# A change to a kernel

A Trainium2 kernel in Tile. Each change is traced through the code before it is run; then its result is given, and at the end why.

## The reference

~~~python
import math
import jax, jax.numpy as jnp
from jax import lax
import numpy as np
D_MODEL = 1024
BATCH = 1
SEQ = 1024
DEPTH = 2
N_A_LAYERS = DEPTH // 2
N_B_LAYERS = DEPTH - N_A_LAYERS
CONV_WIDTH = 31
N_HEADS = 16
N_KV_HEADS = 4
HEAD_DIM = 64
Q_PER_KV = N_HEADS // N_KV_HEADS
WINDOW = 128
BLOCK = 128
ROPE_DIM = HEAD_DIM // 4
ROPE_THETA = 500000.0
D_FF = 4 * D_MODEL
PLE_DIM = 256
DEEPNORM_ALPHA = (2 * DEPTH) ** 0.25
DEEPNORM_BETA = (8 * DEPTH) ** -0.25
LN_EPS = 1e-5
kernel_name = "yoco_conformer_swa_sink_deepnorm"
def layer_norm(x, g, b):
    xf = x.astype(jnp.float32)
    mu = jnp.mean(xf, axis=-1, keepdims=True)
    var = jnp.mean(jnp.square(xf - mu), axis=-1, keepdims=True)
    y = (xf - mu) * lax.rsqrt(var + LN_EPS)
    return (y * g.astype(jnp.float32) + b.astype(jnp.float32)).astype(x.dtype)
def rope_tables(seq_len):
    pos = jnp.arange(seq_len, dtype=jnp.float32)
    inv_freq = ROPE_THETA ** (-jnp.arange(0, ROPE_DIM, 2, dtype=jnp.float32) / ROPE_DIM)
    ang = pos[:, None] * inv_freq[None, :]
    return jnp.cos(ang)[:, None, :], jnp.sin(ang)[:, None, :]
def partial_rope(t, cos, sin):
    half = ROPE_DIM // 2
    x1 = t[..., :half].astype(jnp.float32)
    x2 = t[..., half:ROPE_DIM].astype(jnp.float32)
    rot = jnp.concatenate([x1 * cos - x2 * sin, x2 * cos + x1 * sin], axis=-1).astype(t.dtype)
    return jnp.concatenate([rot, t[..., ROPE_DIM:]], axis=-1)
def conformer_conv(x, w_in, b_in, w_dw, b_dw, ln_g, ln_b, w_out, b_out):
    h = x @ w_in + b_in
    a, gate = jnp.split(h, 2, axis=-1)
    h = a * jax.nn.sigmoid(gate)
    h = lax.conv_general_dilated(
        h, w_dw[:, None, :], window_strides=(1,), padding=[(CONV_WIDTH - 1, 0)],
        dimension_numbers=("NWC", "WIO", "NWC"), feature_group_count=D_MODEL) + b_dw
    h = jax.nn.silu(layer_norm(h, ln_g, ln_b))
    return h @ w_out + b_out
def shared_banded_kv(x, w_k, w_v, cos, sin):
    B, T, _ = x.shape
    nb = T // BLOCK
    k = partial_rope((x @ w_k).reshape(B, T, N_KV_HEADS, HEAD_DIM), cos, sin)
    v = (x @ w_v).reshape(B, T, N_KV_HEADS, HEAD_DIM)
    def band(t):
        tb = t.reshape(B, nb, BLOCK, N_KV_HEADS, HEAD_DIM)
        prev = jnp.pad(tb, ((0, 0), (1, 0), (0, 0), (0, 0), (0, 0)))[:, :-1]
        return jnp.concatenate([prev, tb], axis=2)
    return band(k), band(v)
def band_mask(nb):
    n = jnp.arange(nb)[:, None, None]
    a = jnp.arange(BLOCK)[None, :, None]
    s = jnp.arange(2 * BLOCK)[None, None, :]
    qpos = n * BLOCK + a
    kpos = (n - 1) * BLOCK + s
    rel = qpos - kpos
    return (kpos >= 0) & (rel >= 0) & (rel < WINDOW)
def swa_sink_attention(x, w_q, sinks, w_o, kk, vv, cos, sin):
    B, T, _ = x.shape
    nb = T // BLOCK
    q = partial_rope((x @ w_q).reshape(B, T, N_HEADS, HEAD_DIM), cos, sin)
    q = q.reshape(B, nb, BLOCK, N_KV_HEADS, Q_PER_KV, HEAD_DIM)
    scores = jnp.einsum("bnqkgd,bnskd->bnkgqs", q, kk,
                        preferred_element_type=jnp.float32) * (1.0 / math.sqrt(HEAD_DIM))
    mask = band_mask(nb)[None, :, None, None]
    scores = jnp.where(mask, scores, -jnp.inf)
    sink = sinks.astype(jnp.float32).reshape(1, 1, N_KV_HEADS, Q_PER_KV, 1, 1)
    lse = jnp.logaddexp(jax.nn.logsumexp(scores, axis=-1, keepdims=True), sink)
    probs = jnp.exp(scores - lse).astype(vv.dtype)
    out = jnp.einsum("bnkgqs,bnskd->bnqkgd", probs, vv)
    return out.reshape(B, T, N_HEADS * HEAD_DIM) @ w_o
def sq_relu_mlp(x, w_up, w_down):
    return jnp.square(jax.nn.relu(x @ w_up)) @ w_down
def setup_inputs(seed: int = 0) -> dict:
    key = jax.random.key(seed)
    ks = jax.random.split(key, 32)
    f32 = jnp.float32
    def nrm(k, shape, scale):
        return jax.random.normal(k, shape, f32) * scale
    def gain(k, shape):
        return 1.0 + 0.02 * jax.random.normal(k, shape, f32)
    D = D_MODEL
    HD = N_HEADS * HEAD_DIM
    KVD = N_KV_HEADS * HEAD_DIM
    return {
        "x": nrm(ks[0], (BATCH, SEQ, D), 1.0),
        "p": nrm(ks[1], (DEPTH, BATCH, SEQ, PLE_DIM), 1.0),
        "conv_w_in": nrm(ks[2], (N_A_LAYERS, D, 2 * D), D ** -0.5),
        "conv_b_in": nrm(ks[3], (N_A_LAYERS, 2 * D), 0.02),
        "conv_w_dw": nrm(ks[4], (N_A_LAYERS, CONV_WIDTH, D), CONV_WIDTH ** -0.5),
        "conv_b_dw": nrm(ks[5], (N_A_LAYERS, D), 0.02),
        "conv_ln_g": gain(ks[6], (N_A_LAYERS, D)),
        "conv_ln_b": nrm(ks[7], (N_A_LAYERS, D), 0.02),
        "conv_w_out": nrm(ks[8], (N_A_LAYERS, D, D), D ** -0.5 * DEEPNORM_BETA),
        "conv_b_out": nrm(ks[9], (N_A_LAYERS, D), 0.02),
        "kv_w_k": nrm(ks[10], (D, KVD), D ** -0.5),
        "kv_w_v": nrm(ks[11], (D, KVD), D ** -0.5),
        "attn_w_q": nrm(ks[12], (N_B_LAYERS, D, HD), D ** -0.5),
        "attn_sinks": nrm(ks[13], (N_B_LAYERS, N_HEADS), 0.5),
        "attn_w_o": nrm(ks[14], (N_B_LAYERS, HD, D), HD ** -0.5 * DEEPNORM_BETA),
        "mix_ln_g": gain(ks[15], (DEPTH, D)),
        "mix_ln_b": nrm(ks[16], (DEPTH, D), 0.02),
        "mlp_w_up": nrm(ks[17], (DEPTH, D, D_FF), D ** -0.5),
        "mlp_w_down": nrm(ks[18], (DEPTH, D_FF, D), D_FF ** -0.5 * DEEPNORM_BETA),
        "mlp_ln_g": gain(ks[19], (DEPTH, D)),
        "mlp_ln_b": nrm(ks[20], (DEPTH, D), 0.02),
        "ple_w_proj": nrm(ks[21], (DEPTH, PLE_DIM, D), PLE_DIM ** -0.5),
        "ple_w_gate": nrm(ks[22], (DEPTH, D, D), D ** -0.5),
    }
def reference(x, p, conv_w_in, conv_b_in, conv_w_dw, conv_b_dw, conv_ln_g, conv_ln_b,
              conv_w_out, conv_b_out, kv_w_k, kv_w_v, attn_w_q, attn_sinks, attn_w_o,
              mix_ln_g, mix_ln_b, mlp_w_up, mlp_w_down, mlp_ln_g, mlp_ln_b,
              ple_w_proj, ple_w_gate):
    T = x.shape[1]
    cos, sin = rope_tables(T)
    kk = vv = None
    for i in range(DEPTH):
        if i < N_A_LAYERS:
            y = conformer_conv(x, conv_w_in[i], conv_b_in[i], conv_w_dw[i], conv_b_dw[i],
                               conv_ln_g[i], conv_ln_b[i], conv_w_out[i], conv_b_out[i])
        else:
            if i == N_A_LAYERS:
                kk, vv = shared_banded_kv(x, kv_w_k, kv_w_v, cos, sin)
            j = i - N_A_LAYERS
            y = swa_sink_attention(x, attn_w_q[j], attn_sinks[j], attn_w_o[j], kk, vv, cos, sin)
        x = layer_norm(DEEPNORM_ALPHA * x + y, mix_ln_g[i], mix_ln_b[i])
        x = layer_norm(DEEPNORM_ALPHA * x + sq_relu_mlp(x, mlp_w_up[i], mlp_w_down[i]),
                       mlp_ln_g[i], mlp_ln_b[i])
        x = x + (p[i] @ ple_w_proj[i]) * jax.nn.sigmoid(x @ ple_w_gate[i])
    return x
_drawn_inputs = setup_inputs
def setup_inputs(seed=0):
    import zlib
    import numpy as np
    out = dict(_drawn_inputs(seed))
    spreads = {}
    factors = {'conv_b_in': 8.0,
     'conv_b_dw': 7.799,
     'conv_ln_g': 8.0,
     'conv_ln_b': 8.0,
     'conv_b_out': 4.578,
     'attn_sinks': 8.0}
    for name, (base, spread) in spreads.items():
        noise = np.random.default_rng([zlib.crc32(name.encode()), seed]).standard_normal(out[name].shape)
        drawn = base * np.exp(spread * noise) if base else spread * noise
        out[name] = __import__('jax').numpy.asarray(drawn.astype(out[name].dtype))
    for name, factor in factors.items():
        out[name] = (out[name] * factor).astype(out[name].dtype)
    return out
~~~

## The kernel

This version passes the check below. Parts that the changes do not touch are left out, as marked.

~~~python
import contextlib
import numpy as np
import concourse.bacc as _bacc
import concourse.bass as bass
import concourse.tile as tile
from concourse import mybir
from concourse.bass_utils import run_bass_kernel_spmd as _run
F32 = mybir.dt.float32
F32R = mybir.dt.float32r
AF = mybir.ActivationFunctionType
ALU = mybir.AluOpType
AXIS = mybir.AxisListType.X
P = 128
T = 1024
D = 1024
KB = D // P
NT = T // P
HT = 512
TAPS = 31
NH = 16
HD = 64
ROPE = 16
THETA = 500000.0
ALPHA = 4.0 ** 0.25
EPS = 1e-5
NFF = 4 * D // P
NEG = -1.0e30
WSLOTS = 5
PH = 4
CG = P // PH // 2
NG = 8
SHIFTS = (TAPS + 2 * PH - 2) // PH
EC = SHIFTS * P
HIST = SHIFTS - 1
U = T // PH
LO = 288
LAG = 5
ZC = 288
WAIT = 250.0
GATE_GROUPS = (
# ... lines 41 to 43 left out
PAIRS = ((0, 1), (2, 3), (4, 5), (6, 7))
MIX_GROUPS = (
    (((0, 1, 2, 3), (4, 5, 6, 7)), PAIRS), (PAIRS, PAIRS),
)
SLOTS = dict(raw=2, wh=WSLOTS, wl=WSLOTS, zz=1, A=9, B=8, X=8, E=4, bo=2, g=4, z=4, t=5, v=1, sm=16,
             ps=6, tr=2, sc=0, pv=0)
LATE = 100
EMBED_BY = 150
MARK = (3, 3)
HEAD, TAIL = (4, 2), 2
NC = 8
DOWN = (0,), (1, 2), (3, 4), (5, 6), (7,)
GRAIN = 64
WARM = 7
EARLY = 2
PLAN = (
# ... lines 60 to 69 left out
CST = 256 + NT * 32 + 2 * NH
SLACK = 900.0
# ... lines 72 to 104 left out
    def __init__(self, tag, shape, dtype, space):
        self.tag, self.shape, self.dtype, self.space = tag, shape, dtype, space
        self.tile = None
        self.slot = None
        self.users = 0
        self.end = 0.0
        self.cells = {}
class View:
    def __init__(self, buf, idx, np_, steps=()):
        self.buf, self.idx, self.parts, self.steps = buf, idx, np_, steps
    @property
    def n(self):
        return int(self.idx.size)
    def __getitem__(self, k):
        if not isinstance(k, tuple):
            k = (k,)
        p = self.parts
        if isinstance(k[0], slice):
            p = len(range(*k[0].indices(p)))
        return View(self.buf, self.idx[k[1:]], p, self.steps + (("get", k),))
    def rearrange(self, pat, **kw):
        return View(self.buf, _np_rearrange(self.idx, pat, kw), self.parts, self.steps + (("rea", pat, kw),))
    def bitcast(self, dt):
        return View(self.buf, self.idx, self.parts, self.steps + (("bit", dt),))
    def scatter(self, f, parts, cols, reps):
        i = np.broadcast_to(self.idx[cols], (reps, len(range(*cols.indices(self.idx.shape[0])))))
        return View(self.buf, i, parts, self.steps + (("fn", f),))
    def unsqueeze(self, ax):
        return View(self.buf, np.expand_dims(self.idx, ax - 1), self.parts, self.steps + (("uns", ax),))
    def to_broadcast(self, shape):
        return View(self.buf, np.broadcast_to(self.idx, shape[1:]), self.parts, self.steps + (("bro", shape),))
    def real(self):
# ... lines 137 to 151 left out
    def cells(self):
        if self.buf.space == bass.MemoryType.PSUM:
            return (0,)
        return sorted(set((self.idx.ravel() // GRAIN).tolist()))
# ... lines 156 to 158 left out
    def __init__(self, rec, eng):
        self.rec, self.eng = rec, eng
    def __getattr__(self, name):
        return lambda *a, **k: self.rec.record(self.eng, name, a, k)
TABLE = {"Sigmoid": 1, "Silu": 2, "Exp": 3}
class Recorder:
    def __init__(self):
        self.ops = []
        self.tags = {}
        self.offset = 0
        self.gate = None
        self.slack = 0.0
        self.tensor, self.vector, self.scalar, self.gpsimd, self.sync = (
            Engine(self, e) for e in ("tensor", "vector", "scalar", "gpsimd", "sync")
        )
        self.either = Engine(self, "either")
    def slots(self, tag, names):
        self.tags[tag] = dict(free=[(0.0, n) for n in names], queue=[])
    def _op(self, eng, name, args, kw):
        o = Op()
        o.eng, o.name, o.args, o.kw = eng, name, args, kw
        o.prio = len(self.ops) + self.offset
        o.deps, o.outs, o.bufs, o.left, o.ready, o.end = {}, [], {}, 0, 0.0, 0.0
        o.num = len(self.ops)
        o.slack = self.slack
        o.alloc = None
        self.ops.append(o)
        return o
    def tile(self, tag, shape, dtype=F32, space="SB"):
        b = Buf(tag, list(shape), dtype, space)
        o = self._op("alloc", "alloc", (), {})
        o.alloc = b
        b.maker = o
        return View(b, np.arange(int(np.prod(shape[1:]))).reshape(shape[1:]), shape[0])
    def move(self, src, dst):
        o = self._op("alloc", "move", (src, dst), {})
        o.alloc = Buf(src, None, None, None)
    def record(self, eng, name, args, kw):
        o = self._op(eng, name, args, kw)
        outs = [v for k, v in kw.items() if k in ("out", "accum_out")]
        if "out" not in kw:
            outs.insert(0, args[0])
        allv = [v for v in list(args) + list(kw.values()) if isinstance(v, View)]
        deps = o.deps
        if self.gate is not None:
            deps[self.gate] = True
        for v in allv:
            w = any(v is x for x in outs)
            b = v.buf
            b.last = o
            if b not in o.bufs:
                o.bufs[b] = True
                b.users += 1
                deps[b.maker] = True
            excl = w or b.space == bass.MemoryType.PSUM
            for c in v.cells():
                st = b.cells.get(c)
# ... lines 216 to 222 left out
                else:
                    st[1].append(o)
        o.outv, o.allv = outs, allv
        o.dur = self.cost(o, outs, allv)
        return o
    @contextlib.contextmanager
    def later(self, by):
        self.offset += by
        yield
        self.offset -= by
    @contextlib.contextmanager
    def after(self, what):
        self.gate = what if isinstance(what, Op) else what.buf.last
        yield
        self.gate = None
    def cost(self, o, outs, allv):
        e, n = o.eng, o.name
        f = outs[0].n if outs and isinstance(outs[0], View) else 1024
        if e == "tensor":
            if n == "transpose":
                return 113.5
            return f * 0.4427
        if n == "dma_start":
            return 880.0 if e == "gpsimd" else 380.0
        if e == "scalar":
            t = 60.0 + f * 0.85
            if n == "activation":
                t += sum(c for k, c in (("bias", 90.0), ("scale", 130.0), ("accum_out", 110.0)) if isinstance(o.kw.get(k), View))
            return t
        if e == "gpsimd":
            if n == "tensor_tensor":
                return 460.0 if o.kw["op"] == ALU.pow else 90.0 + 2.2 * f
            return 160.0 + 1.17 * f
        psum = any(v.buf.space == bass.MemoryType.PSUM for v in allv)
        if n == "tensor_scalar" and not psum:
            return 100.0 + f * 0.69
        if n in ("bn_stats", "tensor_reduce"):
            return 69.0 + 1.042 * allv[-1].n
        if n == "reciprocal":
            return 60.0 + 6.3 * f
        t = 120.0 if isinstance(o.kw.get("scalar"), View) else 70.0
        return t + f * 1.042
    def schedule(self):
        import heapq
        for o in self.ops:
            o.deps.pop(o, None)
            o.left = len(o.deps)
            for x in o.deps:
                x.outs.append(o)
        engs = ("tensor", "vector", "scalar", "gpsimd", "sync")
        held = dict(vector=0.0, gpsimd=0.0)
        def both(o):
            if o.eng == "gpsimd":
                return o.name not in ("memset", "dma_start") and o.outv[0].n > 8
            if o.eng != "vector":
                return False
            if o.name == "tensor_copy":
                src = o.allv
            else:
                src = [v for k, v in o.kw.items() if k in ("in0", "in1") and isinstance(v, View)]
            return len(src) > 1 and not any(v.buf.space == bass.MemoryType.PSUM for v in src)
        free = dict.fromkeys(engs, 0.0)
        fut = {e: [] for e in engs}
# ... lines 286 to 289 left out
        lat = 200.0
        same = dict(vector=127.0, scalar=93.0, gpsimd=100.0)
        def delay(o, x):
            a, b = o.eng, x.eng
            if a in ("alloc", "sync") or b == "alloc":
                return 0.0
            if a == b and x.name != "dma_start":
                return same.get(a, 0.0)
            return 200.0 if a == "tensor" else 260.0 if b == "tensor" else 150.0
        def enable(o):
            if o.eng == "alloc":
                return
            for e in ("vector", "gpsimd") if o.eng == "either" else (o.eng,):
                heapq.heappush(fut[e], (o.ready, o.prio, o.num, o))
        def finish(o, end):
            o.end = end
            order.append(o)
            for x in o.outs:
                r = end + delay(o, x) + (0.0 if o.eng in ("tensor", "alloc") else x.slack)
                if r > x.ready:
                    x.ready = r
# ... lines 311 to 313 left out
            for b in o.bufs:
                b.users -= 1
                b.end = max(b.end, end)
                if b.users == 0 and b.slot is not None:
                    heapq.heappush(self.tags[b.tag]["free"], (b.end + lat, b.slot))
                    serve(b.tag)
        def serve(tag):
# ... lines 321 to 392 left out
    def issue(self, tc, make):
        nc = tc.nc
        with tc.manual_schedule():
            for o in self.schedule():
                if o.eng == "alloc":
                    if o.name == "alloc":
                        o.alloc.tile = make(o.alloc)
                    continue
                a = [v.real() if isinstance(v, View) else v for v in o.args]
                k = {n: v.real() if isinstance(v, View) else v for n, v in o.kw.items()}
                getattr(getattr(nc, o.eng), o.name)(*a, **k)
class Stream:
    def __init__(self, em):
        self.em = em
        self.units = []
        self.tiles = []
        self.head = 0
        self.freed = 0
    def add(self, *aps):
        self.units += aps
    def pump(self):
        while len(self.tiles) < min(len(self.units), self.freed + WSLOTS):
            u = self.units[len(self.tiles)]
            self.tiles.append(u() if callable(u) else self.em.prep(u))
    def get(self, n):
        self.pump()
        assert self.head + n <= len(self.tiles), (self.head, n, len(self.tiles))
        r = self.tiles[self.head : self.head + n]
        self.head += n
        return r
    def done(self, n):
        self.freed += n
        self.pump()
class Emit:
    def __init__(self, tc, d):
        self.tc = tc
        self.nc = Recorder()
        self.d = d
        self.hid_tags = ("A", "X")
    def const(self, name, shape, dt):
        self.nc.slots(name, [name])
        return self.nc.tile(name, shape, dt)
    def sb(self, tag, dt=F32, n=HT):
        return self.nc.tile(tag, (P, n), dt)
    def pair(self, tag, dt=F32):
        if tag != "E":
            return self.sb(tag, dt), self.sb(tag, dt)
        w = self.sb("E", dt, 2 * HT)
        return w[:, 0:HT], w[:, HT : 2 * HT]
    def small(self, n):
        return self.nc.tile("sm", (P, n))
    def ps(self, tag="ps"):
        return self.nc.tile(tag, (P, HT), F32, bass.MemoryType.PSUM)
    def prep(self, ap, blocks=None):
        nc = self.nc
        raw = nc.tile("raw", (P, 1024), F32)
        wh = nc.tile("wh", (P, 1024), F32R)
        wl = nc.tile("wl", (P, 1024), F32R)
# ... lines 451 to 461 left out
    def split(self, src, h, l):
        self.nc.scalar.copy(h, src)
        self.nc.vector.tensor_tensor(out=l, in0=src, in1=h.bitcast(F32), op=ALU.subtract)
    def mm3(self, ps, trip, start=True, stop=True, more=False):
        nc = self.nc
        n = len(trip)
        kw = dict(skip_group_check=True) if more else {}
        for i, (lh, ll, rh, rl) in enumerate(trip):
            nc.tensor.matmul(ps, lh, rh, start=start and i == 0, stop=False, **kw)
            nc.tensor.matmul(ps, lh, rl, start=False, stop=False, **kw)
            nc.tensor.matmul(ps, ll, rh, start=False, stop=stop and i == n - 1, **kw)
# ... lines 473 to 488 left out
    def transpose4(self, srcs, slack=0.0):
        ps = self.ps("tr")
        self.nc.slack = slack
        for j, s in enumerate(srcs):
            self.nc.tensor.transpose(ps[:, j * P : (j + 1) * P], s, self.ident)
        self.nc.slack = 0.0
        return ps
    def blocks(self, a):
        return [a[:, j * P : (j + 1) * P] for j in range(4)]
    def to_xT(self, xt, t):
        for q in range(2):
            pv = self.transpose4(self.blocks(xt[q]), SLACK).rearrange("p (a b) -> p a b", a=4)
            sl = (slice(None), slice(4 * q, 4 * q + 4), slice(t * P, (t + 1) * P))
            self.split(pv, self.xTh[sl], self.xTl[sl])
    def phases_to_xT(self, h):
        nc = self.nc
        for kb in range(KB):
            ps = self.ps("tr")
            pv = ps.rearrange("p (u f) -> p f u", f=PH)
            nc.slack = SLACK
            for f in range(PH):
                nc.tensor.transpose(pv[:, f], self.x[h * PH + f][kb // 4][:, kb % 4 * P : (kb % 4 + 1) * P], self.ident)
            nc.slack = 0.0
            sl = (slice(None), kb, slice(h * HT, (h + 1) * HT))
            self.split(ps, self.xTh[sl], self.xTl[sl])
    def load_row(self, tag, ap):
        r = []
        for q in range(2):
            v = self.sb(tag)
            self.nc.sync.dma_start(v, ap[:, q * HT : (q + 1) * HT].to_broadcast([P, HT]))
            r.append(v)
        return r
    def layer_norm(self, t, gb, spill=None):
# ... lines 522 to 530 left out
        if spill:
            for q in range(2):
                nc.sync.dma_start(spill[t][:, q * HT : (q + 1) * HT], xt[q])
    def xs(self, kb, lo, n):
        return self.xTh[:, kb, lo : lo + n], self.xTl[:, kb, lo : lo + n]
    def tok_group(self, tiles, us, last=False):
# ... lines 537 to 549 left out
    def setup(self):
        nc, d = self.nc, self.d
        self.cc = self.const("cst", (P, CST), F32)[:, 0 : 32 + 64 + CG]
        self.ident = self.const("ident", (P, P), F32)
        self.mhalf = self.const("mhalf", (P, 32), F32)[:, 0:1]
        nc.gpsimd.memset(self.mhalf, -0.5)
        self.xTh = self.const("xTh", (P, KB, T), F32R)
        self.xTl = self.const("xTl", (P, KB, T), F32R)
    def warm_up(self):
        nc = self.nc
        z = self.sb("t", F32R)
        nc.vector.memset(z.bitcast(F32), 0.0)
        ps = self.ps()
        for k in range(WARM):
            nc.tensor.matmul(ps, z[:, 0:P], z, start=True, stop=True)
    def load_xT(self, h, kb, queue):
        raw = self.sb("X")
        queue.dma_start(raw, self.d["xT"][kb, :, h * HT : (h + 1) * HT])
        sl = (slice(None), kb, slice(h * HT, (h + 1) * HT))
        self.split(raw, self.xTh[sl], self.xTl[sl])
    def conv(self):
# ... lines 571 to 574 left out
        LOW = slice(P // 2, P)
# ... lines 576 to 583 left out
        Z = {}
        def conv_in(c):
            us = ws.get(2)
            for h in range(2):
                pp = [self.ps() for s in range(2)]
                def part(s, kb):
                    wh, wl = us[kb // 4]
                    o = (kb % 4) * 256 + (1 - s) * P
                    tr = [(wh[:, o : o + P], wl[:, o : o + P], *self.xs(kb, h * HT, HT))]
                    self.mm3(pp[s], tr, kb == 0, kb == KB - 1)
# ... lines 594 to 612 left out
                for j in range(NG):
                    if h == 0 and j % 2 == 0:
                        scr[c, j // 2] = nc.tile(f"scr{c}_{j // 2}", (P, 2 * U), F32, bass.MemoryType.DRAM)
# ... lines 616 to 624 left out
        def taps(c):
            n = PH * SHIFTS
            for jj in range(2):
# ... lines 628 to 630 left out
                V = wc[:, 4 * n : 12 * n].rearrange("p (a o f) -> p a o f", o=2, f=PH)
# ... lines 632 to 637 left out
                V = V.rearrange("p a o f -> p (a o f)")
                pss = [self.ps() for k in range(2)]
                for j in range(2):
                    G = nc.tile("B", (P, 2 * LO), F32R)
# ... lines 642 to 740 left out
        self.mix_out(0, d["w_out"], gb, range(NT))
    def embed(self, i, cols, tag):
        for k in self.embed_tiles(i, cols, tag):
            pass
    def embed_tiles(self, i, cols, tag):
        nc, d, ws = self.nc, self.d, self.ws
        ws.add(d["pT"][i, 0], d["w_proj"][i, cols[0]], d["pT"][i, 1], *[d["w_proj"][i, q] for q in cols[1:]])
# ... lines 748 to 776 left out
    def square(self, src, tag="t"):
        nc = self.nc
        r = self.sb(tag)
        nc.scalar.activation(r, src, AF.Relu)
        sq = r if src.buf.space == bass.MemoryType.PSUM else src
        nc.scalar.activation(sq, r, AF.Square)
        return sq
    def store(self, i, f, what, src):
        o = f % 4 // 2 * HT
        self.nc.sync.dma_start(self.hid[i][f // 4, what][:, o : o + HT], src)
    def keep(self, i, f, c):
# ... lines 788 to 793 left out
        w = nc.tile("zz", (P, 1024), F32)
# ... lines 795 to 807 left out
    def up(self, f, h, u):
        wh, wl = u
        ps = self.ps()
        self.mm3(ps, [
            (wh[:, kb * P : (kb + 1) * P], wl[:, kb * P : (kb + 1) * P], *self.xs(kb, h * HT, HT)) for kb in range(KB)
        ])
        return self.square(ps)
    def pair_units(self, i, f):
        nc, d = self.nc, self.d
        raw, S = {}, {}
        L, R = slice(0, HT), slice(HT, 2 * HT)
        def slot(srcs, parts):
            wh = nc.tile("wh", (P, 1024), F32R)
            wl = nc.tile("wl", (P, 1024), F32R)
            for s, c in zip(srcs, parts):
                nc.scalar.copy(wh[:, c], s)
                nc.vector.tensor_tensor(out=wl[:, c], in0=s, in1=wh[:, c].bitcast(F32), op=ALU.subtract)
            return wh, wl
        def load(k):
            raw[k] = nc.tile("raw", (P, 1024), F32)
            nc.sync.dma_start(raw[k], d["w_up"][i, f + k])
        def u0():
            load(0)
            wh = nc.tile("wh", (P, 1024), F32R)
            wl = nc.tile("wl", (P, 1024), F32R)
            nc.scalar.copy(wh, raw[0])
            nc.vector.tensor_tensor(out=wl, in0=raw[0], in1=wh.bitcast(F32), op=ALU.subtract)
            return wh, wl
        def u1():
            load(1)
            S[1], S[2] = self.sb("g"), self.sb("g")
            nc.vector.tensor_tensor(out=S[1], in0=raw[1][:, L], in1=raw[1][:, R], op=ALU.add)
            nc.vector.tensor_tensor(out=S[2], in0=S[1], in1=raw[0][:, L], op=ALU.subtract)
            return slot((S[2], S[1]), (L, R))
        def u2():
            S[3], S[4] = self.sb("g"), self.sb("g")
            nc.vector.tensor_tensor(out=S[3], in0=raw[0][:, L], in1=raw[1][:, L], op=ALU.subtract)
            nc.vector.tensor_tensor(out=S[4], in0=raw[0][:, R], in1=S[2], op=ALU.subtract)
            return slot((S[3], S[4]), (L, R))
        def u3():
            return slot((raw[1][:, R],), (L,))
# ... lines 849 to 851 left out
        def quarter(k, h):
            return [x[:, k, h * HT : (h + 1) * HT] for x in (self.xTh, self.xTl)]
        def f(x):
            return x.bitcast(F32)
        def tt(a, b, op, out=None):
            o = self.sb("z") if out is None else out
            nc.vector.tensor_tensor(out=o, in0=a, in1=b, op=op)
            return o
        def two(tag):
            return self.pair(tag, F32R)
# ... lines 862 to 884 left out
    def mlp(self, i):
        nc, d, ws = self.nc, self.d, self.ws
        tags, xtags = (dict(zip((2, 1, 3, 4), "XAEB")), "EB") if i == 0 else (dict(zip((2, 1, 3, 4), "XEAB")), "AB")
        first, last = list(range(HEAD[i])), list(range(NFF - TAIL, NFF))
# ... lines 889 to 898 left out
        def alone(f):
            c = {}
            for j in range(2):
                u = ws.get(1)[0]
                for h in range(2):
                    c[j, h] = self.up(f + j, h, u)
                ws.done(1)
            self.keep(i, f, c)
        for f in first[4::2]:
            alone(f)
        T = self.token_forms(tags)
# ... lines 910 to 913 left out
        def prod(u, half, B, ps=None):
            wh, wl = u
            o = half * HT
            more = ps is not None
            ps = ps if more else self.ps()
            self.mm3(ps, [
                (wh[:, o + k * P : o + (k + 1) * P], wl[:, o + k * P : o + (k + 1) * P], *B[k]) for k in range(4)
            ], not more, True, more)
            return ps
        def copy(ps, tag="t"):
            v = self.sb(tag)
            nc.scalar.copy(v, ps)
            return v
        def plus(a, ps):
            nc.vector.tensor_tensor(out=a, in0=a, in1=ps, op=ALU.add)
            return a
# ... lines 930 to 963 left out
    def add_to(self, t, q, ps):
        xt = self.x[t][q]
        if (t, q) in self.scaled:
            self.nc.vector.tensor_tensor(out=xt, in0=xt, in1=ps, op=ALU.add)
        else:
            self.scaled.add((t, q))
            self.nc.vector.scalar_tensor_tensor(out=xt, in0=xt, scalar=ALPHA, in1=ps, op0=ALU.mult, op1=ALU.add)
    def form(self, src, tag=None):
# ... lines 972 to 984 left out
    def part(self, ps, A, B, t, start=True, stop=True, more=False):
        tk = slice(t * P, (t + 1) * P)
        self.mm3(ps, [(a[0][:, tk], a[1][:, tk], *b) for a, b in zip(A, B)], start, stop, more)
    def quarter(self, tag, ap):
        v = self.nc.tile(tag, (P, 1024), F32)
        self.nc.sync.dma_start(v, ap)
        return v
    def down_seven(self, i, cs, start, end):
        nc, d = self.nc, self.d
        sub, add = ALU.subtract, ALU.add
        n = len(cs)
        tags = self.hid_tags
        def A(tag, what):
            return [self.quarter(tag, self.hid[i][c, what]) for c in cs]
        def B(tag, j, q):
            return [self.quarter(tag, d["w_down"][i, c, j, q]) for c in cs]
        def halves(tag, other):
            if start:
                return [list(self.pair(tags[other])) for c in cs]
            return [[self.sb(tag), self.sb(tag)] for c in cs]
        def tt(out, a, b, op):
            for o, x, y in zip(out, a, b):
                if not any(isinstance(v, list) for v in (o, x, y)):
                    nc.vector.tensor_tensor(out=o, in0=x, in1=y, op=op)
                    continue
                o, x, y = (v if isinstance(v, list) else [v[:, 0:HT], v[:, HT : 2 * HT]] for v in (o, x, y))
                for k in range(2):
                    nc.vector.tensor_tensor(out=o[k], in0=x[k], in1=y[k], op=op)
            return out
# ... lines 1014 to 1029 left out
        def residual(h, q, mark=None):
            with nc.after(mark) if mark else contextlib.nullcontext():
                for t in range(4 * h, 4 * h + 4):
                    nc.sync.dma_start(self.x[t][q], self.mid[i][t][:, q * HT : (q + 1) * HT])
# ... lines 1034 to 1066 left out
        else:
            s4 = A("wh", "s4")
        if end:
            gb = self.load_row("g", d["mlp_g"][i : i + 1]), self.load_row("g", d["mlp_b"][i : i + 1])
        product(s4, b22, [(0, 1)], one, last=end)
        if not start:
            s3 = A("wh", "s3")
        two = product(s3, t3, [(1, 1)], None, end)
        a22, b21 = A("raw", (1, 1)), B("wl", 1, 0)
        t4 = tt(b21, b21, t2, sub)
        product(a22, t4, [(1, 0)], two, end, end)
    def ple(self, i):
        nc, d, ws = self.nc, self.d, self.ws
        for cc in range(2):
            ws.add(*[d["w_gate"][i, cc, u] for u in range(4)])
        for cc in range(2):
            us = ws.get(4)
            cs = slice(cc * HT, (cc + 1) * HT)
            for g in GATE_GROUPS[i][cc]:
# ... lines 1086 to 1088 left out
                pss = self.tok_group(g, us)
                for ps, t in zip(pss, g):
                    xt = self.x[t][cc]
                    pr = self.sb("t")
# ... lines 1093 to 1105 left out
    def last_tile(self, us, cs):
# ... lines 1107 to 1110 left out
        for k in range(2):
# ... lines 1112 to 1121 left out
            nc.vector.tensor_tensor(out=xt, in0=xt, in1=s[:, h], op=ALU.add)
            nc.sync.dma_start(self.d["out"][t * P : (t + 1) * P, cs][:, h], xt)
    def dram(self, v, rows, cols, f, parts):
        i = np.concatenate([np.arange(cols.start, cols.stop) + r * T for r in rows])
        return View(v.buf, i, parts, (("fn", f),))
    def part_rows(self, u, h):
        wh, wl = u
        ps = self.ps()
        self.mm3(ps, [
            (wh[:, kb * P : (kb + 1) * P], wl[:, kb * P : (kb + 1) * P], *self.xs(kb, h * HT, HT)) for kb in range(KB)
        ])
        return ps
    def scaled_split(self, src, h, l):
        nc = self.nc
        nc.scalar.mul(h, src, HD ** -0.5)
        nc.vector.scalar_tensor_tensor(
            out=l, in0=src, scalar=HD ** -0.5, in1=h.bitcast(F32), op0=ALU.mult, op1=ALU.subtract
        )
    def keep_rows(self, what, pair, parts, row, first, step, h):
        cols = slice(h * HT, (h + 1) * HT)
        n = parts.stop - parts.start
        for v, t in zip(what, pair):
            dst = self.dram(
                v, (row,), cols, lambda a: a[first : first + (n - 1) * step + 1 : step, cols], n
            )
            self.nc.sync.dma_start(dst, t.bitcast(F32)[parts])
    def keep_query(self, src, row, first, step, h):
        pair = [self.sb("A", F32R) for k in range(2)]
        self.scaled_split(src, *pair)
        self.keep_rows(self.qd, pair, slice(0, P), row, first, step, h)
    def rope_queries(self, x1, x2, h):
        nc = self.nc
        cs, sn = (v[:, h * HT : (h + 1) * HT] for v in self.rt)
        for k, (a, b, op) in enumerate(((x1, x2, ALU.subtract), (x2, x1, ALU.add))):
            m, n = self.sb("t"), self.sb("t")
            nc.vector.tensor_tensor(out=m, in0=a, in1=cs, op=ALU.mult)
            nc.vector.tensor_tensor(out=n, in0=b, in1=sn, op=ALU.mult)
            nc.either.tensor_tensor(out=m, in0=m, in1=n, op=op)
            self.keep_query(m, k, 4 * k, 8, h)
    def keep_keys(self, k, ps, h):
        nc = self.nc
        hi, lo = (self.sb("A", F32R) for j in range(2))
        if k:
            self.split(ps, hi, lo)
            self.keep_rows(self.kd, (hi, lo), slice(0, 64), 3, 2, 4, h)
            self.keep_rows(self.kd, (hi, lo), slice(64, P), 4, 3, 4, h)
            return
        cs, sn = (v[:, h * HT : (h + 1) * HT] for v in self.rt)
        m, n = self.sb("t"), self.sb("t")
        r, a, b = slice(0, 64), slice(0, 32), slice(32, 64)
        nc.vector.tensor_tensor(out=m[r], in0=ps[r], in1=cs[r], op=ALU.mult)
        nc.vector.tensor_tensor(out=n[a], in0=ps[b], in1=sn[a], op=ALU.mult)
        nc.vector.tensor_tensor(out=n[b], in0=ps[a], in1=sn[b], op=ALU.mult)
        nc.vector.tensor_tensor(out=m[a], in0=m[a], in1=n[a], op=ALU.subtract)
        nc.vector.tensor_tensor(out=m[b], in0=m[b], in1=n[b], op=ALU.add)
        self.split(ps[64:P], hi[64:P], lo[64:P])
        self.split(m[r], hi[r], lo[r])
        self.keep_rows(self.kd, (hi, lo), a, 0, 0, 8, h)
        self.keep_rows(self.kd, (hi, lo), b, 1, 4, 8, h)
        self.keep_rows(self.kd, (hi, lo), slice(64, P), 2, 1, 4, h)
    def load_queries(self, n, g):
        q = self.sb("X", F32R)
        tk = slice(n * P, (n + 1) * P)
        rows = (0, 1) + tuple(2 + 3 * (g // 2) + c for c in range(3))
        for k, v in enumerate(self.qd):
            src = self.dram(
                v, rows, tk, lambda a: a.rearrange("(h r) t -> r h t", r=HD)[:, 4 * g : 4 * g + 4, tk], HD
            )
            dst = q.bitcast(F32)[k * HD : (k + 1) * HD].rearrange("p (h t) -> p h t", h=4)
            self.nc.sync.dma_start(dst, src)
        return q
    def load_keys(self, n, g):
        e = self.sb("E", F32R, 768).rearrange("p (k t) -> p k t", k=2)
        lo = max(n - 1, 0) * P
        w = (n + 2) * P - lo
        for k, v in enumerate(self.kd):
            for r in range(2):
                src = self.dram(
                    v, range(5), slice(lo, lo + w),
                    lambda a: a.rearrange("(g r) t -> r g t", r=HD)[:, g, lo : lo + w], HD,
                )
                self.nc.sync.dma_start(e.bitcast(F32)[r * HD : (r + 1) * HD, k, 0:w], src)
        return e
    def load_values(self, n, gp, vf):
        nc = self.nc
        t = self.sb("v", F32R)
        v, d = (t[:, k * 256 : (k + 1) * 256].rearrange("p (g s e) -> p g s e", g=2, s=2) for k in range(2))
        def src(m):
            o = m % 2 * 256 + gp * P
            return vf[m // 2][:, o : o + P].rearrange("p (g e) -> p g e", g=2)
        self.split(src(n), v[:, :, 0, :], v[:, :, 1, :])
        if n:
            w = self.sb("t")[:, 0:P].rearrange("p (g e) -> p g e", g=2)
            nc.either.tensor_tensor(out=w, in0=src(n), in1=src(n - 1), op=ALU.subtract)
            self.split(w, d[:, :, 0, :], d[:, :, 1, :])
        return v, d
    def attention(self):
        nc, d, ws = self.nc, self.d, self.ws
        ac = self.sb("cst", n=CST)
        nc.sync.dma_start(ac[:, 0:256], d["aconst"])
        self.mine, self.mask = ac[:, 0:P], ac[:, P:256]
        self.sink = ac[:, 256 : 256 + NH]
        nc.sync.dma_start(self.sink, d["sinks"].to_broadcast([P, NH]))
        self.rt = [self.sb("E", n=T) for k in range(2)]
        for k in range(2):
# ... lines 1227 to 1238 left out
        def rest(s, c, halves):
            u = ws.get(1)[0]
            for h in halves:
                self.keep_query(self.part_rows(u, h), 2 + 3 * s + c, s * HT + c + 1, 4, h)
            ws.done(1)
# ... lines 1244 to 1247 left out
        def value_rows(t):
            ps = self.ps()[:, 0:256]
            self.mm3(ps, [
                (*self.xs(kb, t * P, P), *[w[:, kb % 4 * 256 : (kb % 4 + 1) * 256] for w in vu[kb // 4]])
                for kb in range(KB)
            ])
            nc.scalar.copy(vf[t // 2][:, t % 2 * 256 : (t % 2 + 1) * 256], ps)
# ... lines 1255 to 1260 left out
        def beside(gp, n):
            for what, *k in PLAN[gp].get(n, ()):
                if what == "query":
                    rest(*k)
                elif what == "value":
                    value_rows(*k)
                    if k[0] == NT - 1:
                        ws.done(2)
                elif what == "load":
                    self.load_residual(range(0, 4))
                elif what == "weight":
                    ws.add(*[d["w_o"][0, u] for u in range(4)])
                    self.ou = ws.get(4)
# ... lines 1274 to 1277 left out
        for gp in range(2):
            before = None
            for n in range(NT):
                tk = slice(n * P, (n + 1) * P)
                if gp:
                    v = self.sb("zz").rearrange("p (k t) -> p k t", k=4)
# ... lines 1284 to 1309 left out
    def load_residual(self, tiles):
        nc = self.nc
        for t in tiles:
            self.x[t] = [self.sb("BA"[t // 4]) for q in range(2)]
            for q in range(2):
                nc.sync.dma_start(self.x[t][q], self.xsp[t // 4][t % 4 * P : (t % 4 + 1) * P, q * HT : (q + 1) * HT])
    def out_tiles(self, cc, g, us, gb=None, last=False):
        nc = self.nc
        for ps, t in zip(self.tok_group(g, us, last=last), g):
            xt = self.x[t][cc]
            nc.vector.scalar_tensor_tensor(out=xt, in0=xt, scalar=ALPHA, in1=ps, op0=ALU.mult, op1=ALU.add)
            if cc:
                self.layer_norm(t, gb, self.mid[1])
    def scores(self, n, g, q, keys):
# ... lines 1324 to 1326 left out
        s = nc.tile("z", (P, 2 * ZC)).rearrange("p (a b) -> p a b", a=4)
        nc.gpsimd.tensor_copy(s[:, :, P], self.sink[:, 4 * g : 4 * g + 4])
        for jj in range(2):
            ps = self.ps("sc").rearrange("p (a b) -> p a b", a=2)
            for j in range(2):
                qs = q[:, (2 * jj + j) * P : (2 * jj + j + 1) * P]
                nc.tensor.matmul(ps[:, j, 0:w], qs, keys[:, 0, ks], start=True, stop=False)
                nc.tensor.matmul(ps[:, j, 0:w], qs, keys[:, 1, ks], start=False, stop=True)
            dst = s[:, 2 * jj : 2 * jj + 2, 0:P]
            if n == 0:
                mask = self.mask.unsqueeze(1).to_broadcast([P, 2, P])
                nc.vector.tensor_tensor(out=dst, in0=ps[:, :, 0:P], in1=mask, op=ALU.add)
                continue
            nc.scalar.copy(dst, ps[:, :, 0:P])
            mine = self.mine.bitcast(mybir.dt.int32).unsqueeze(1).to_broadcast([P, 2, P])
            nc.vector.copy_predicated(dst, mine, ps[:, :, P : 2 * P])
        sm = self.small(16)
        nm, su = (sm[:, 4 * i : 4 * i + 4] for i in range(2))
# ... lines 1345 to 1349 left out
        for h in range(4):
            nc.gpsimd.tensor_scalar(
                out=s[:, h, 0:P], in0=s[:, h, 0:P], scalar1=su[:, h : h + 1], scalar2=0.0, op0=ALU.mult, op1=ALU.add
            )
        return s
    def values(self, s, n, gl, gp, before, vd):
# ... lines 1356 to 1360 left out
        def v(x):
            return x[:, gl].rearrange("p s e -> p (s e)")
        tr = [(v((before or vd)[0]), p) for p in pT]
        if n:
            for p in pT:
                m = self.sb("A", F32R)
                nc.gpsimd.affine_select(
                    out=m, in_=p, pattern=[[0, 4], [1, P]], compare_op=ALU.is_ge, fill=0.0, base=0, channel_multiplier=-1
                )
                tr.append((v(vd[1]), m))
        for i, (l, r) in enumerate(tr):
            nc.tensor.matmul(po, l, r, start=i == 0, stop=i == len(tr) - 1)
        pv = po.rearrange("p (a e t) -> p a e t", a=2, e=2)
        s = self.sb("t")[:, 0:256].rearrange("p (a t) -> p a t", a=2)
        for e in range(2):
            r = slice(e * HD, (e + 1) * HD)
            nc.scalar.copy(s[r], pv[0:HD, :, e, :])
            nc.vector.tensor_tensor(out=s[r], in0=s[r], in1=pv[HD:P, :, e, :], op=ALU.add)
        g = 2 * gp + gl
        tk = slice(n * P, (n + 1) * P)
        if gp:
            sl = (slice(None), slice(2 * g, 2 * g + 2), tk)
            self.split(s, self.xTh[sl], self.xTl[sl])
            return
        nc.sync.dma_start(self.ad.rearrange("p (k t) -> p k t", k=4)[:, 2 * g : 2 * g + 2, tk], s)
    def program(self):
        nc = self.nc
        for tag, n in SLOTS.items():
            nc.slots(tag, [f"{tag}{i}" for i in range(n)])
        for i in range(2):
            for t in range(NT):
                nc.slots(f"proj{i}_{t}", [f"proj{i}_{t}"])
        for h in range(2):
            nc.slots(f"xsp{h}", [f"xsp{h}"])
        for c in range(8):
            for j in range(NG // 2):
                nc.slots(f"scr{c}_{j}", [f"scr{c}_{j}"])
        self.proj = [[nc.tile(f"proj{i}_{t}", (P, D), F32, bass.MemoryType.DRAM) for t in range(NT)] for i in range(2)]
        self.xsp = [nc.tile(f"xsp{h}", (T // 2, D), F32, bass.MemoryType.DRAM) for h in range(2)]
        for i in range(2):
            for t in range(NT):
                nc.slots(f"mid{i}_{t}", [f"mid{i}_{t}"])
            for c in range(NC):
                for k in range(8):
                    nc.slots(f"hid{i}_{c}_{k}", [f"hid{i}_{c}_{k}"])
        for k in ("qdh", "qdl", "kdh", "kdl", "ad"):
            nc.slots(k, [k])
        self.qd = [nc.tile(k, (NH * HD, T), F32, bass.MemoryType.DRAM) for k in ("qdh", "qdl")]
        self.kd = [nc.tile(k, (4 * HD, T), F32, bass.MemoryType.DRAM) for k in ("kdh", "kdl")]
        self.ad = nc.tile("ad", (P, 4 * T), F32, bass.MemoryType.DRAM)
        self.mid = [[nc.tile(f"mid{i}_{t}", (P, D), F32, bass.MemoryType.DRAM) for t in range(NT)] for i in range(2)]
        forms = [(0, 0), (0, 1), (1, 0), (1, 1), "s1", "s2", "s3", "s4"]
        self.hid = [
            {
                (c, v): nc.tile(f"hid{i}_{c}_{k}", (P, 1024), F32, bass.MemoryType.DRAM)
                for c in range(NC) for k, v in enumerate(forms) if v in (forms[:4] if c == 0 else forms[:1] + forms[2:])
            }
            for i in range(2)
        ]
        self.ws = Stream(self)
        self.setup()
        self.conv()
        self.mlp(0)
        self.ple(0)
        self.attention()
        self.mlp(1)
        self.ple(1)
    def run(self):
        tc = self.tc
        self.program()
        with (
            tc.tile_pool(name="sb", bufs=1) as sb,
            tc.tile_pool(name="psum", bufs=1, space=bass.MemoryType.PSUM) as pp,
            tc.tile_pool(name="dram", bufs=1, space=bass.MemoryType.DRAM) as dr,
        ):
            pools = {"SB": sb, "PSUM": pp, "DRAM": dr}
            count = [0]
            def make(b):
                count[0] += 1
                return pools[b.space].tile(b.shape, b.dtype, tag=b.slot, name=f"{b.slot}_{count[0]}")
            self.nc.issue(tc, make)
def layout(a):
    c = np.ascontiguousarray
    def tokmov(w):
        k = w.shape[0] // P
        n = w.shape[1] // HT
        return c(w.reshape(k // 2, 2, P, n, HT).transpose(3, 0, 2, 1, 4).reshape(n, k // 2, P, 1024))
# ... lines 1448 to 1456 left out
    def cm(v):
        return v.reshape(8, P).T
# ... lines 1459 to 1466 left out
    r["cconst"] = c(
        np.concatenate(
            [
                cm(bi[:D]), cm(bi[D:]),
                cm(np.asarray(a["conv_ln_g"])[0]), cm(np.asarray(a["conv_ln_b"])[0]),
                np.tile(bd, (2 * PH, 1)), np.tile(np.eye(CG, dtype=np.float32), (2 * PH, 1)),
# ... lines 1473 to 1479 left out
    ang = np.tile(f, P // len(f))[:, None] * np.arange(T, dtype=np.float32)[None, :]
# ... lines 1481 to 1483 left out
    r["w_out"] = tokmov(np.asarray(a["conv_w_out"])[0])
    def rows(w, heads, dims):
        w = w.reshape(KB, P, -1, HD)[:, :, heads][:, :, :, dims]
        return w.reshape(KB, P, -1).transpose(1, 0, 2)
    wq, wk = np.asarray(a["attn_w_q"])[0], np.asarray(a["kv_w_k"])
# ... lines 1489 to 1509 left out
def kernel(**inputs):
    arrays = layout(inputs)
    nc = _bacc.Bacc("TRN2", target_bir_lowering=False, num_devices=1, dynamic_dma_scratch_size=1024)
    d = {k: nc.dram_tensor("in_" + k + "_dram", v.shape, F32, kind="ExternalInput").ap() for k, v in arrays.items()}
    o = nc.dram_tensor("out_0_dram", (1, T, D), F32, kind="ExternalOutput").ap()
    d["out"] = o.rearrange("b t d -> (b t) d")
    with tile.TileContext(nc) as tc:
        Emit(tc, d).run()
    r = _run(nc, [{"in_" + k + "_dram": v for k, v in arrays.items()}], core_ids=[0])
    return r.results[0]["out_0_dram"]
~~~

## The check

Each version is built for the chip and then run in the instruction-level simulator with its race detector on. The run must end, and the outputs must be finite and agree with the reference within bounds. A version can fail by a data race, a semaphore race, a deadlock, NaN or inf, wrong values, a read of memory that it has not written, or a refusal by the build. The simulator fills memory that was never written with NaN and refuses most reads of bytes that still belong to an earlier tile. Tile gives a tile its slot at its first write; tiles of one tag take their slots in the order in which the code first writes them, while other ready work may be reordered; a deadlock over slots is found when the kernel is built.

## Change 1, to the kernel above

~~~diff
--- before.py
+++ after.py
@@ -243,7 +243,7 @@
                 return 113.5
             return f * 0.4427
         if n == "dma_start":
-            return 880.0 if e == "gpsimd" else 380.0
+            return 880.0 if e == "gpsimd" else 620.0 if any(s[0] == "fn" for v in allv for s in v.steps) else 420.0
         if e == "scalar":
             t = 60.0 + f * 0.85
             if n == "activation":
@@ -1137,18 +1137,28 @@
         nc.vector.scalar_tensor_tensor(
             out=l, in0=src, scalar=HD ** -0.5, in1=h.bitcast(F32), op0=ALU.mult, op1=ALU.subtract
         )
-    def keep_rows(self, what, pair, parts, row, first, step, h):
+    def keep_query_rows(self, pair, row, first, step, h):
+        cols = slice(h * HT, (h + 1) * HT)
+        end = first + (P - 1) * step + 1
+        for k, t in enumerate(pair):
+            dst = self.dram(
+                self.qd, (row + 8 * k,), cols, lambda a, k=k: a.rearrange("(x k) t -> x k t", k=2)[first:end:step, k, cols], P
+            )
+            self.nc.sync.dma_start(dst, t.bitcast(F32))
+    def keep_key_rows(self, pair, parts, row, first, step, h):
         cols = slice(h * HT, (h + 1) * HT)
         n = parts.stop - parts.start
-        for v, t in zip(what, pair):
+        end = first + (n - 1) * step + 1
+        for k, t in enumerate(pair):
             dst = self.dram(
-                v, (row,), cols, lambda a: a[first : first + (n - 1) * step + 1 : step, cols], n
+                self.kd, (row + 8 * k,), cols, lambda a, k=k: a.rearrange("(x j) (k t) -> x j k t", j=2, k=2)[first:end:step, :, k, cols], n
             )
-            self.nc.sync.dma_start(dst, t.bitcast(F32)[parts])
+            src = t.bitcast(F32)[parts].unsqueeze(1).to_broadcast([n, 2, HT])
+            self.nc.sync.dma_start(dst, src)
     def keep_query(self, src, row, first, step, h):
         pair = [self.sb("A", F32R) for k in range(2)]
         self.scaled_split(src, *pair)
-        self.keep_rows(self.qd, pair, slice(0, P), row, first, step, h)
+        self.keep_query_rows(pair, row, first, step, h)
     def rope_queries(self, x1, x2, h):
         nc = self.nc
         cs, sn = (v[:, h * HT : (h + 1) * HT] for v in self.rt)
@@ -1163,8 +1173,8 @@
         hi, lo = (self.sb("A", F32R) for j in range(2))
         if k:
             self.split(ps, hi, lo)
-            self.keep_rows(self.kd, (hi, lo), slice(0, 64), 3, 2, 4, h)
-            self.keep_rows(self.kd, (hi, lo), slice(64, P), 4, 3, 4, h)
+            self.keep_key_rows((hi, lo), slice(0, 64), 3, 2, 4, h)
+            self.keep_key_rows((hi, lo), slice(64, P), 4, 3, 4, h)
             return
         cs, sn = (v[:, h * HT : (h + 1) * HT] for v in self.rt)
         m, n = self.sb("t"), self.sb("t")
@@ -1176,31 +1186,26 @@
         nc.vector.tensor_tensor(out=m[b], in0=m[b], in1=n[b], op=ALU.add)
         self.split(ps[64:P], hi[64:P], lo[64:P])
         self.split(m[r], hi[r], lo[r])
-        self.keep_rows(self.kd, (hi, lo), a, 0, 0, 8, h)
-        self.keep_rows(self.kd, (hi, lo), b, 1, 4, 8, h)
-        self.keep_rows(self.kd, (hi, lo), slice(64, P), 2, 1, 4, h)
+        self.keep_key_rows((hi, lo), a, 0, 0, 8, h)
+        self.keep_key_rows((hi, lo), b, 1, 4, 8, h)
+        self.keep_key_rows((hi, lo), slice(64, P), 2, 1, 4, h)
     def load_queries(self, n, g):
         q = self.sb("X", F32R)
         tk = slice(n * P, (n + 1) * P)
         rows = (0, 1) + tuple(2 + 3 * (g // 2) + c for c in range(3))
-        for k, v in enumerate(self.qd):
-            src = self.dram(
-                v, rows, tk, lambda a: a.rearrange("(h r) t -> r h t", r=HD)[:, 4 * g : 4 * g + 4, tk], HD
-            )
-            dst = q.bitcast(F32)[k * HD : (k + 1) * HD].rearrange("p (h t) -> p h t", h=4)
-            self.nc.sync.dma_start(dst, src)
+        rows += tuple(r + 8 for r in rows)
+        src = self.dram(self.qd, rows, tk, lambda a: a.rearrange("(h r) t -> r h t", r=P)[:, 4 * g : 4 * g + 4, tk], P)
+        self.nc.sync.dma_start(q.bitcast(F32).rearrange("p (h t) -> p h t", h=4), src)
         return q
     def load_keys(self, n, g):
         e = self.sb("E", F32R, 768).rearrange("p (k t) -> p k t", k=2)
         lo = max(n - 1, 0) * P
-        w = (n + 2) * P - lo
-        for k, v in enumerate(self.kd):
-            for r in range(2):
-                src = self.dram(
-                    v, range(5), slice(lo, lo + w),
-                    lambda a: a.rearrange("(g r) t -> r g t", r=HD)[:, g, lo : lo + w], HD,
-                )
-                self.nc.sync.dma_start(e.bitcast(F32)[r * HD : (r + 1) * HD, k, 0:w], src)
+        hi = (n + 2) * P
+        src = self.dram(
+            self.kd, (*range(5), *range(8, 13)), slice(lo, hi),
+            lambda a: a.rearrange("(g r) (k t) -> r g k t", r=P, k=2)[:, g, :, lo:hi], P,
+        )
+        self.nc.sync.dma_start(e.bitcast(F32)[:, :, 0 : hi - lo], src)
         return e
     def load_values(self, n, gp, vf):
         nc = self.nc
@@ -1403,10 +1408,10 @@
             for c in range(NC):
                 for k in range(8):
                     nc.slots(f"hid{i}_{c}_{k}", [f"hid{i}_{c}_{k}"])
-        for k in ("qdh", "qdl", "kdh", "kdl", "ad"):
+        for k in ("qd", "kd", "ad"):
             nc.slots(k, [k])
-        self.qd = [nc.tile(k, (NH * HD, T), F32, bass.MemoryType.DRAM) for k in ("qdh", "qdl")]
-        self.kd = [nc.tile(k, (4 * HD, T), F32, bass.MemoryType.DRAM) for k in ("kdh", "kdl")]
+        self.qd = nc.tile("qd", (NH * P, T), F32, bass.MemoryType.DRAM)
+        self.kd = nc.tile("kd", (4 * P, 2 * T), F32, bass.MemoryType.DRAM)
         self.ad = nc.tile("ad", (P, 4 * T), F32, bass.MemoryType.DRAM)
         self.mid = [[nc.tile(f"mid{i}_{t}", (P, D), F32, bass.MemoryType.DRAM) for t in range(NT)] for i in range(2)]
         forms = [(0, 0), (0, 1), (1, 0), (1, 1), "s1", "s2", "s3", "s4"]
~~~

### Trace

1. Hunks in the diff's order.
 - `cost`: a `dma_start` not on gpsimd is estimated at 620 if any View has a `"fn"` step, else 420 (was 380).
 - `keep_rows` is split into `keep_query_rows` (writes `self.qd`) and `keep_key_rows` (writes `self.kd`, broadcast SBUF source). `keep_query` calls the first.
 - `keep_keys`: five call sites renamed, with the same parts, row, first, step and h.
 - `load_queries`: two DMAs of 64 partitions become one of 128, into the tag `X` tile.
 - `load_keys`: four DMAs become one of 128 partitions, into the tag `E` tile.
 - `program`: DRAM tags `qdh`, `qdl`, `kdh`, `kdl` become `qd` of (2048, 1024) and `kd` of (512, 2048).

2. Cost. `any(s[0] == "fn" for v in allv for s in v.steps)` needs every member of `allv` to be a View. `allv` is built with `isinstance(v, View)`, so DRAM inputs and `d["out"]` drop out. Every printed step is a tuple whose first item is a string. The value only feeds the estimates of the kernel's own scheduler.

3. Could a changed estimate break ordering? `issue` walks one list from `self.schedule()` inside `tc.manual_schedule()`, and semaphores come from Tile for that list. Dependencies in `record` come from cells, not durations. A different list is still ordered by `deps`. Slot assignment lives in `serve` and `schedule`, both partly left out. The number of tiles per tag is unchanged: one `X` per `load_queries`, one `E` per `load_keys`, two `A` per `keep_query`, two `A` per `keep_keys`. However, `o.prio = len(self.ops) + self.offset` shifts, since a `load_keys` records three fewer ops and a `load_queries` one fewer. That can move work under `later` relative to other work. The printed lines show no allocation that must overtake another on account of this, but the heap logic is not fully visible, so a small risk remains.

4. Query layout. The old `q` had hi of dim r on partition r and lo on 64 + r. The new write uses `a.rearrange("(x k) t -> x k t", k=2)[first:end:step, k, cols]`, so `qd` row is 2x + k with x = 64h + r, that is 128h + 2r + k. The load uses `"(h r) t -> r h t", r=P`, so partition 2r + k holds part k of dim r. The four heads `4*g : 4*g + 4` land in four 128-column pieces, as `scores` slices them with `(2 * jj + j) * P`.

5. Key layout, which must match. The old `e` held each key dim on partitions r and 64 + r, hi in k=0 and lo in k=1. The new write is `"(x j) (k t) -> x j k t", j=2, k=2` indexed `[first:end:step, :, k, cols]`. Row 2x + j with x = 64g + dim, for j = 0 and 1, is row 128g + 2dim + j, at column 1024k + t. The load `"(g r) (k t) -> r g k t", r=P` gives partition 2dim + j, free (k, t). Contraction against `keys[:, 0, ks]` sums qh·kh and ql·kh per dim, and against `keys[:, 1, ks]` qh·kl and ql·kl. These are the previous four products, in another partition order on both operands alike.

6. Bounds on x. For queries `qd` has 1024 values of x. In `rope_queries`, first = 4k, step 8: k=1 gives end = 4 + 1016 + 1 = 1021. In `rest`, s=1, c=2: first = 512 + 3 = 515, step 4, end = 515 + 508 + 1 = 1024. For keys x is below 256: row 0 ends at 249, row 1 at 253, row 2 at 1 + 252 + 1 = 254, row 3 at 255, row 4 at 256. All fit, and each slice has P or n entries.

7. Is every DRAM byte of a load written beforehand? Query dims 0 mod 8 and 4 mod 8 come from rows 0 and 1. Dims 1, 2, 3 mod 4 of eight heads come from rows 2 + 3s + c. Heads 4g to 4g+3 belong to s = g // 2, the rows named in `load_queries`. Keys: 0 mod 8, 4 mod 8, then 1, 2, 3 mod 4 cover all 64 dims; each write covers both j, and the loop covers both k. No row is left as NaN.

8. Dependency cells. `dram` builds indices as `np.arange(cols.start, cols.stop) + r * T`. Query writes use rows 0 to 7 for hi and 8 to 15 for lo; the load adds `rows += tuple(r + 8 for r in rows)`. Key writes use 0 to 4 and 8 to 12; the load names `(*range(5), *range(8, 13))`. Could two names collide? Row 4 ends below index 5120 and row 8 starts at 8192, so no. Columns on writes are halves of 512, and a load from lo to hi contains only indices of those rows. For n=4, lo=384 and hi=768, cells come from both halves, so the load waits on writes of both. `cells` only divides by 64; the update lines in `record` are partly left out, but all these views take the same path.

9. Lambda capture. `lambda a, k=k:` binds k at creation, so the deferred `real` cannot see a later k. `first`, `end`, `step`, `cols`, `lo`, `hi`, `g` and `tk` do not change after creation within their calls.

10. Broadcast source: `t.bitcast(F32)[parts].unsqueeze(1).to_broadcast([n, 2, HT])`. In the View, idx (512,) stays after the partition slice, becomes (1, 512), then broadcasts to `shape[1:]` = (2, 512). Sizes equal the destination [n, 2, 512]. The partition is dim 0 only and the repeated dim has step 0. Is a repeated source legal for a DMA? The Trainium skill's DMA page warns against a destination naming an element twice and says a source may repeat. The destination rows 2x and 2x+1 are distinct, so the warning does not apply. Both sides are F32, so no cast is needed on the SP queue.

11. `parts` values are 0:32, 32:64, 64:128 and 0:64. A DMA of 32 or 64 partitions stays inside `t`, which `split` wrote on those partitions of `hi` and `lo` before. Cells ignore partitions, so a DMA waits on more than it needs, never less.

12. Load shapes. Query: destination [128, 4, 128] and source [128, 4, 128], 512 runs of 512 bytes, far below 65,535 descriptors per engine. Keys: n=0 has lo=0, hi=256; n=2 has lo=128, hi=512, width 384, exactly the tile's 768 / 2. Which n call `load_keys` is in left-out lines of `attention`; width and bounds equal the old `w`, so n=7 would have been over before as well. For n=0 columns 256 to 383 of each k stay unwritten in the old and the new form alike, while the used span is the same 0:w.

13. Tile's view. `qd` and `kd` are single DRAM tiles with interleaved rows; a store of lo and a store of hi touch different rows. If Tile's overlap test is conservative the stores only wait on earlier ones; in a single issue order, such waits point backwards. SBUF grows by nothing, `qd` is as large as the old pair, and `kd` is 4 MiB of HBM.

14. Old names. `self.qd` and `self.kd` are no longer lists. Every printed user (`keep_query_rows`, `keep_key_rows`, both loads) takes the tile itself, and no printed `keep_rows` call remains. Left-out lines of `attention` cannot be checked for another use.

15. Weighing. No fault was found: layouts on both sides of the contraction agree, coverage and bounds are full, and dependency cells match. The riskiest new access is the broadcast store into `kd`, closed by distinct rows `2x + j` and the equal permutation in `load_keys`. The remaining doubt is a shifted schedule meeting slots in unseen code. The forecast is that it passes.

Verdict before the run: it passes the check (chance of passing: 87 in 100).

### Result

The version passed the check.

## Why change 1 passed

A near version produced NaN or inf:

~~~text
NonfiniteError: kd_256_320 has 32768 nan elements, 50%
~~~

From that version to this one:

~~~diff
--- before.py
+++ after.py
@@ -1143,5 +1143,5 @@
         for k, t in enumerate(pair):
             dst = self.dram(
-                self.qd, (row + 8 * k,), cols, lambda a: a.rearrange("(x k) t -> x k t", k=2)[first:end:step, k, cols], P
+                self.qd, (row + 8 * k,), cols, lambda a, k=k: a.rearrange("(x k) t -> x k t", k=2)[first:end:step, k, cols], P
             )
             self.nc.sync.dma_start(dst, t.bitcast(F32))
@@ -1152,5 +1152,5 @@
         for k, t in enumerate(pair):
             dst = self.dram(
-                self.kd, (row + 8 * k,), cols, lambda a: a.rearrange("(x j) (k t) -> x j k t", j=2, k=2)[first:end:step, :, k, cols], n
+                self.kd, (row + 8 * k,), cols, lambda a, k=k: a.rearrange("(x j) (k t) -> x j k t", j=2, k=2)[first:end:step, :, k, cols], n
             )
             src = t.bitcast(F32)[parts].unsqueeze(1).to_broadcast([n, 2, HT])
~~~

The easiest place to break is the capture of `k` in the two new stores. `dram` only keeps the function, as `("fn", f)`. The printed `issue` calls `v.real()` after `program()` has recorded everything, so the loop over `enumerate(pair)` ended long before, with `k` at 1. `lambda a, k=k:` fixes each store's own value: hi goes to `k` 0, lo to `k` 1.

The near version lacks only that default. Both stores of a pair then address `k` 1: lo lands over hi, and the `k` 0 half of `kd` is never written. The message says `kd` has 32768 NaN elements, 50%. Likely the read is `load_keys` at n=0: 128 partitions × 2 × 256 columns = 65536 elements, of which the `k` 0 half is 32768. `qd` has the same fault in the near version, but the message names only `kd`.

With `k` bound, the layouts agree. Queries put part k of dim r on partition 2r + k; keys put dim r on 2r and 2r + 1, so the contraction forms the old products in another partition order. The rule, that a closure reads its variable when called, is Python's; the code shows the late call. The broadcast source is fine by the Trainium skill's DMA page: a source may repeat, and the destination rows `2x + j` are distinct.

The trace in hindsight. The forecast was right. Step 9 decided it, with steps 4 and 5 for the matching layouts and step 7 for coverage. One clause is false: step 13 says that a store of lo and a store of hi touch different rows. That holds in `qd`, but in `kd` both go to the same rows 2x + j and differ only in their columns, 1024k + t. The bytes are still disjoint, so the forecast does not change. Steps 3 and 14 rested on left-out lines: the slot heap in `schedule` and `serve`, and possible other users of `self.qd` and `self.kd` in `attention`. The pass settles both for this build, and also the doubt in step 13 about Tile's overlap test on the interleaved rows. Step 12 left open which n call `load_keys`; the pass shows that no call failed the check's bounds. Nothing was run on a chip.

To carry over. When a DMA's access pattern is built by a function kept at record time and called at issue, check that every loop variable it uses, here the hi/lo index `k`, is bound at creation; otherwise one half of the buffer is written twice and the other never.
